# A change to a kernel

A Trainium2 kernel in Tile. Each change is traced through the code before it is run; then its result is given, and at the end why.

## The inputs

From the reference program:

~~~python
D_MODEL = 1024
BATCH = 1
SEQ = 128
DEPTH = 2
DEC_BATCH = 1
DEC_SEQ = 1024
PAST_LEN = 128
GRID_W = 64
HEAD_DIM = 64
N_ATT_HEADS = 4
ATT_WIDTH = N_ATT_HEADS * 2 * HEAD_DIM
N_FOURIER_GROUPS = 4
FOURIER_GROUP_DIM = 64
FOURIER_WIDTH = N_FOURIER_GROUPS * FOURIER_GROUP_DIM
N_GMLP_HEADS = 4
GMLP_HEAD_DIM = 64
GMLP_WIDTH = N_GMLP_HEADS * GMLP_HEAD_DIM
CHUNK = 128
MIX_WIDTH = ATT_WIDTH + FOURIER_WIDTH + GMLP_WIDTH
IN_WIDTH = 4 * ATT_WIDTH + 2 * FOURIER_WIDTH + 3 * GMLP_WIDTH
ROPE_THETA = 10000.0
DEEPNORM_ALPHA = (2.0 * DEPTH) ** 0.25
DEEPNORM_BETA = (8.0 * DEPTH) ** -0.25
LN_EPS = 1e-5
RMS_EPS = 1e-5
BLOCK_Q = 128
kernel_name = 'hybrid_diffattn_fnet_gmlp_flow_step'
_drawn_inputs = setup_inputs
def setup_inputs(seed: int = 0) -> dict:
    key = jax.random.key(seed)
    ks = jax.random.split(key, 20)
    f32 = jnp.float32
    def nrm(k, shape, s):
        return jax.random.normal(k, shape, f32) * s
    return {
        'x_prompt': nrm(ks[0], (BATCH, SEQ, D_MODEL), 1.0),
        'x_sample': nrm(ks[1], (DEC_BATCH, DEC_SEQ, D_MODEL), 1.0),
        'c': nrm(ks[2], (DEC_BATCH, D_MODEL), 1.0),
        'cache_k': nrm(ks[3], (DEC_BATCH, DEPTH, N_ATT_HEADS, PAST_LEN, 2 * HEAD_DIM), 1.0),
        'cache_v': nrm(ks[4], (DEC_BATCH, DEPTH, N_ATT_HEADS, PAST_LEN, 2 * HEAD_DIM), 1.0),
        'c_ctx': nrm(ks[5], (D_MODEL,), 1.0),
        'w_ada': nrm(ks[6], (DEPTH, D_MODEL, 3 * D_MODEL), D_MODEL ** -0.5),
        'b_ada': nrm(ks[7], (DEPTH, 3 * D_MODEL), 0.02),
        'w_in': nrm(ks[8], (DEPTH, D_MODEL, IN_WIDTH), D_MODEL ** -0.5),
        'w_out': nrm(ks[9], (DEPTH, MIX_WIDTH, D_MODEL), DEEPNORM_BETA * MIX_WIDTH ** -0.5),
        'lam_q1': nrm(ks[10], (DEPTH, HEAD_DIM), 0.1),
        'lam_k1': nrm(ks[11], (DEPTH, HEAD_DIM), 0.1),
        'lam_q2': nrm(ks[12], (DEPTH, HEAD_DIM), 0.1),
        'lam_k2': nrm(ks[13], (DEPTH, HEAD_DIM), 0.1),
        'subln_w': 1.0 + nrm(ks[14], (DEPTH, 2 * HEAD_DIM), 0.02),
        'fourier_w': nrm(ks[15], (DEPTH, N_FOURIER_GROUPS, FOURIER_GROUP_DIM, FOURIER_GROUP_DIM), FOURIER_GROUP_DIM ** -0.5),
        'gmlp_ws': nrm(ks[16], (DEPTH, N_GMLP_HEADS, CHUNK, CHUNK), CHUNK ** -0.5),
        'gmlp_bs': nrm(ks[17], (DEPTH, N_GMLP_HEADS, CHUNK), 0.02),
        'ln_g': 1.0 + nrm(ks[18], (DEPTH, D_MODEL), 0.02),
        'ln_b': nrm(ks[19], (DEPTH, D_MODEL), 0.02),
    }
def setup_inputs(seed=0):
    import zlib
    import numpy as np
    out = dict(_drawn_inputs(seed))
    spreads = {}
    factors = {'cache_k': 6.319,
     'cache_v': 5.984,
     'lam_q1': 8.0,
     'lam_k1': 8.0,
     'lam_q2': 5.034,
     'lam_k2': 4.164,
     'subln_w': 8.0,
     'gmlp_bs': 8.0}
    for name, (base, spread) in spreads.items():
        noise = np.random.default_rng([zlib.crc32(name.encode()), seed]).standard_normal(out[name].shape)
        drawn = base * np.exp(spread * noise) if base else spread * noise
        out[name] = __import__('jax').numpy.asarray(drawn.astype(out[name].dtype))
    for name, factor in factors.items():
        out[name] = (out[name] * factor).astype(out[name].dtype)
    return out
~~~

## The kernel

This version passes the check below. Parts that the changes do not touch are left out, as marked.

~~~python
import math
from contextlib import ExitStack
import numpy as np
import concourse.bass as bass
import concourse.tile as tile
from concourse import mybir
from concourse._compat import with_exitstack
F32 = mybir.dt.float32
F32R = mybir.dt.float32r
AF = mybir.ActivationFunctionType
ALU = mybir.AluOpType
AX = mybir.AxisListType
D = 1024
L = 2
H = 4
SEQ_S = 1024
SEQ_P = 128
NT = 9
TOK = 1152
CH = 384
KT = 8
ALPHA = (2.0 * L) ** 0.25
LN_EPS = 1e-5
RMS_EPS = 1e-5
LAM_INIT = [0.8 - 0.6 * math.exp(-0.3 * l) for l in range(L)]
SWAP = [k ^ 16 for k in range(32)]
PACE = 2
SHARE = [0.75, 1.25, 1, 1]
EARLY, LATE = 200, 0
MODS_POOL = (1, 4, 7)
MHEAD = 2
MFILL = 450
TAIL = 4
START_X = (1, 2, 0, 1, 1, 1, 1, 2)
START_W = (0, 0, 1, 2, 0, 0, 0, 0)
H_POOL = ()
AFF = 3
NACT = ()
NEARLY = 6
FILL = [1600, 1500, 1500, 2950]
U_Q, U_K, U_V, U_G, U_F, U_GF, U_U, U_VM, U_GM = 0, 4, 8, 12, 16, 18, 20, 22, 24
X_TAGS = {"wr": ("wraw", "woraw", "wada", "tabr", "mr", "ba"), "z": ("zz", "sh", "gt", "vT", "gmt", "gmg", "fot", "vs", "bd", "pqp", "ws", "kc", "vc", "Pp", "modacc"), "Q": ("Q", "bdr", "wsr", "h32"),
          "sq": ("sq", "wft", "dftp", "msq", "bds", "cb")}
X_BUFS = {"wr": 2, "z": 3, "Q": 2, "sq": 3, "X": 2}
X_TAGS = {n: t for t, names in X_TAGS.items() for n in names}
def f(ap):
    return ap.bitcast(F32)
@with_exitstack
def backbone_step(ctx, tc, xs, xp, cT, w_ada, b_ada, w_in, w_out, ckT, cv, lamv, wf, wsT, bsT,
                  ln_g, ln_b, cst, rope, dft, y_s, y_p, new_k, new_v):
    nc = tc.nc
    pe, dve, act, pool, sp = nc.tensor, nc.vector, nc.scalar, nc.gpsimd, nc.sync
    cp = ctx.enter_context(tc.tile_pool(name="cp", bufs=1))
    hp = ctx.enter_context(tc.tile_pool(name="hp", bufs=1))
    wp = ctx.enter_context(tc.tile_pool(name="wp", bufs=3))
    bp = ctx.enter_context(tc.tile_pool(name="bp", bufs=1))
    st = ctx.enter_context(tc.tile_pool(name="st", bufs=4))
    ps = ctx.enter_context(tc.tile_pool(name="ps", bufs=1, space=bass.MemoryType.PSUM))
    dr = ctx.enter_context(tc.tile_pool(name="dr", bufs=1, space=bass.MemoryType.DRAM))
    def psS(shape=(128, 3, 512), name="S"):
        return ps.tile(list(shape), F32, name=name, tag="S", bufs=2)
    def psM(shape=(128, 512), name="mm"):
        return ps.tile(list(shape), F32, name=name, tag="mm", bufs=2)
    def tW(shape, name="w", dt=F32R):
        return wp.tile(list(shape), dt, name=name, tag="W", bufs=3)
    def tX(shape, name="x", dt=F32):
        tag = X_TAGS.get(name, "X")
        return wp.tile(list(shape), dt, name=name, tag=tag, bufs=X_BUFS[tag])
    def tB(tag, shape, name, dt=F32R):
        return bp.tile(list(shape), dt, name=name, tag=tag, bufs=2)
    def tR(shape=(128, TOK), name="r", dt=F32):
        return bp.tile(list(shape), dt, name=name, tag="R", bufs=3)
    def tP(shape=(128, TOK), name="p", dt=F32):
        return bp.tile(list(shape), dt, name=name, tag="P", bufs=3)
    def tA(shape=(128, 2, NT, 256), name="a", dt=F32R):
        return bp.tile(list(shape), dt, name=name, tag="A", bufs=1)
    def small(shape, name, bufs=3, dt=F32):
        return st.tile(list(shape), dt, name=name, tag=name, bufs=bufs)
    cs = cp.tile([128, 256], F32, name="cs")
    sp.dma_start(cs, cst[:, 0:256])
    ident, onesm = cs[:, 0:128], cs[:, 128:256]
    rp = cp.tile([128, 2, SEQ_S], F32, name="rp")
    epsr = cp.tile([128, 1], F32, name="epsr")
    halfn = cp.tile([128, 1], F32, name="halfn")
    dve.memset(epsr, RMS_EPS)
    dve.memset(halfn, -0.5)
    sel2 = cp.tile([128, 2, 2], F32, name="sel2")
    dve.memset(sel2, 0.0)
    for c in range(2):
        dve.memset(sel2[:, c, c:c + 1], 1.0)
    csil = cp.tile([128, KT, 2], F32, name="csil")
    cb = tX([128, 34], "cb")
    modT = [cp.tile([128, 2, KT, 2], F32, name=f"modT{l}") for l in range(L)]
    gate_d = dr.tile([L, 2, D], F32, name="gate_d")
    x1_d = [dr.tile([128, D], F32, name=f"x1_{t}") for t in range(NT)]
    mix_d = [dr.tile([128, NT, 6, 128], F32, name=f"mix_{l}") for l in range(L)]
    neglam = cp.tile([128, L], F32, name="neglam")
    subs = cp.tile([128, L], F32, name="subs")
    qlo = [cp.tile([128, 2, 128], F32R, name=f"qlo{i}") for i in range(2)]
    qps = [cp.tile([128, 2, 128], F32, name=f"qp{i}") for i in range(2)]
    for t in qlo + qps:
        pool.memset(t if t.dtype == F32 else f(t), 0.0)
    def silu_c():
        sp.dma_start(cb, cT)
        c_in = cb[:, 0:16]
        e = tX([128, KT * 2], "gt")
        t = act.activation(e, c_in, AF.Tanh, scale=0.5)
        with tc.issue_after(t.ins):
            act.preload_act_table_set("natural_log_exp_and_others")
        dve.tensor_scalar(e, e, 0.5, 0.5, op0=ALU.mult, op1=ALU.add)
        c2 = csil.rearrange("p k c -> p (k c)")
        dve.tensor_tensor(c2, c_in, e, op=ALU.mult)
    def small_consts():
        lt = tB("K", [128, 512], "lamt", F32)
        sp.dma_start(lt, lamv.partition_broadcast(128))
        pr = tB("V", [128, 256], "lamp", F32)
        dve.tensor_tensor(pr, lt[:, 0:256], lt[:, 256:512], op=ALU.mult)
        s = tX([128, 4], "gt")
        dve.tensor_reduce(s, pr.rearrange("p (a d) -> p a d", a=4), axis=AX.X, op=ALU.add)
        act.activation(s, s, AF.Exp)
        for l in range(L):
            dve.scalar_tensor_tensor(neglam[:, l:l + 1], s[:, L + l:L + l + 1], -LAM_INIT[l], s[:, l:l + 1],
                                     op0=ALU.add, op1=ALU.subtract)
            dve.tensor_scalar(subs[:, l:l + 1], cb[:, 32 + l:33 + l], -0.5 * (1.0 - LAM_INIT[l]), None, op0=ALU.mult)
    def mods_bias(l, part):
        ba = tX([2, D], "ba")
        sp.dma_start(ba, b_ada[l, part * D:(part + 1) * D].partition_broadcast(2))
        return ba
    def mods_finish(l, part, acc, ba):
        for n in range(2):
            dve.tensor_tensor(ba[:, n * 512:(n + 1) * 512], acc[n], ba[:, n * 512:(n + 1) * 512], op=ALU.add)
        if part == 2:
            sp.dma_start(gate_d[l], ba)
            return
        pt = psM((128, KT, 2), "modt")
        for kt in range(KT):
            pe.transpose(pt[:, kt, :], ba[:, kt * 128:(kt + 1) * 128], ident[0:2, 0:2])
        if part == 1:
            dve.tensor_scalar(modT[l][:, 1], pt, 1.0, None, op0=ALU.add)
        else:
            dve.tensor_copy(modT[l][:, 0], pt)
    def mods(l, part):
        acc = [tX([128, D], "macc") for _ in range(2)]
        for kt in range(KT):
            w = tX([128, D], "wada")
            sp.dma_start(w, w_ada[l, kt * 128:(kt + 1) * 128, part * D:(part + 1) * D])
            for c in range(2):
                k = csil[:, kt, c:c + 1]
                if kt == 0:
                    dve.tensor_scalar(acc[c], w, k, None, op0=ALU.mult)
                elif c == 1 and kt in MODS_POOL:
                    act.activation(w, w, AF.Copy, scale=k)
                    pool.tensor_tensor(acc[c], acc[c], w, op=ALU.add)
                else:
                    dve.scalar_tensor_tensor(acc[c], w, k, acc[c], op0=ALU.mult, op1=ALU.add)
            yield 1000
        ba = mods_bias(l, part)
        mres = psS((2, 2, 512), "mres")
        for n in range(2):
            for c in range(2):
                pe.matmul(mres[:, n], lhsT=sel2[:, c], rhs=acc[c][:, n * 512:(n + 1) * 512], start=c == 0, stop=c == 1)
        mods_finish(l, part, [mres[:, n] for n in range(2)], ba)
        yield 1000
    def norm_stats(src, parts=2):
        bs = small([128, 4, 6], "bns", 2)[:, :parts]
        for i in range(parts):
            dve.bn_stats(bs[:, i], src[:, i * D // parts:(i + 1) * D // parts])
        mv = small([128, 2], "mv")
        dve.bn_aggr(mv, bs)
        rs = small([128, 2], "rs")
        dve.tensor_scalar(rs[:, 0:1], mv[:, 1:2], LN_EPS, None, op0=ALU.add)
        pool.tensor_tensor(rs[:, 1:2], rs[:, 0:1], halfn, op=ALU.pow)
        return mv[:, 0:1], rs[:, 1:2]
    def normalize(dst, src, on_act=False):
        mu, rstd = norm_stats(src)
        if on_act:
            nb = small([128, 1], "nb")
            dve.scalar_tensor_tensor(nb, mu, -1.0, rstd, op0=ALU.mult, op1=ALU.mult)
            act.activation(dst, src, AF.Identity, bias=nb, scale=rstd)
        else:
            dve.tensor_scalar(dst, src, mu, rstd, op0=ALU.subtract, op1=ALU.mult)
    x68 = []
    def load_x0(t):
        if t in (5, 6, 8):
            if t == 6:
                x68.append(tB("K", (128, 2, D), "x0", F32))
            xn = tX((128, D), "x0") if t == 5 else x68[0][:, t // 8]
        else:
            xn = (tR if t % 2 else tP)((128, D), "x0")
        sp.dma_start(xn, xp if t == 8 else xs[t * 128:(t + 1) * 128])
        return xn
    Hc = {}
    def new_h(c):
        Hc[c] = hp.tile([128, 2, KT, CH], F32R, name=f"H{c}", tag=f"H{c}", bufs=1)
    def make_h(l, t, xn):
        cnd = 1 if t == 8 else 0
        c, o = t // 3, (t % 3) * 128
        for half in range(2):
# ... lines 199 to 213 left out
            pool.tensor_tensor(lo, h32, f(hi), op=ALU.subtract)
    def make_h_pair(l, c, kp, xs3, h32):
        if c == 1 and kp % 2 == 0:
            pts = [psM((128, CH), "xt") for _ in range(2)]
# ... lines 218 to 236 left out
    def start(proj):
        raw = [hp.tile([128, 3, KT, 256], F32, name="wa", tag=f"H{c}", bufs=1) for c in (1, 2)]
# ... lines 239 to 244 left out
        def project(q):
            for kt in (2 * q, 2 * q + 1):
                for i in range(3):
                    for n, (a, b) in enumerate(((0, 0), (0, 1), (1, 0))):
                        pe.matmul(z[:, i, :CH], lhsT=proj.w[i][:, a, kt, :], rhs=Hc[0][:, b, kt, :],
                                  start=kt == 0 and n == 0, stop=kt == KT - 1 and n == 2)
# ... lines 251 to 297 left out
        for kp in range(4):
            make_h_pair(0, 2, kp, xn[6:9], h2[:, kp % 2])
    def load_unit(l, u, hi, lo, eng=pool, name="wraw"):
        raw = tX([128, KT, 128], name)
        sp.dma_start(raw, w_in[l, u].rearrange("p (k m) -> p k m", k=KT))
        act.activation(hi, raw, AF.Copy)
        eng.tensor_tensor(lo, raw, f(hi), op=ALU.subtract)
    def load_w128(l, u, name="wraw"):
        w = tW([128, 2, KT, 128], "w128")
        load_unit(l, u, w[:, 0], w[:, 1], name=name)
        return w
    def load_w256(l, u):
        whi, wlo = tW([128, KT, 256], "whi"), tW([128, KT, 256], "wlo")
        for j in range(2):
            load_unit(l, u + j, whi[:, :, j * 128:(j + 1) * 128], wlo[:, :, j * 128:(j + 1) * 128], dve if j else pool)
        return whi, wlo
    def mm_dims(w, c, late=None):
        z = psM((128, CH), "z")
        n = 0
        for kt in range(KT):
            for a, b in ((0, 0), (0, 1), (1, 0)):
                pe.matmul(z, lhsT=w[:, a, kt, :], rhs=Hc[c][:, b, kt, :], start=n == 0, stop=n == 23)
                n += 1
            if kt == 3 and late:
                late()
            yield 486
        return z
    def mm_tok(w, ts):
        z = psM((128, len(ts), 256), "zt")
        for i, t in enumerate(ts):
            c, o = t // 3, (t % 3) * 128
            n = 0
            for kt in range(KT):
                for a in range(2):
                    pe.matmul(z[:, i, :], lhsT=Hc[c][:, a, kt, o:o + 128],
                              rhs=w[0][:, kt, :], start=n == 0, stop=False)
                    n += 1
                yield 218
            for kt in range(KT):
                pe.matmul(z[:, i, :], lhsT=Hc[c][:, 0, kt, o:o + 128],
                          rhs=w[1][:, kt, :], start=False, stop=kt == KT - 1)
                if kt % 2:
                    yield 218
        return z
    def silu_to(dst, z, tmp):
        act.activation(tmp, z, AF.Exp, scale=-1.0)
        act.activation(tmp, tmp, AF.Ln, bias=1.0)
        act.activation(tmp, tmp, AF.Exp, scale=-1.0)
        dve.tensor_tensor(dst, z, tmp, op=ALU.mult)
    def rotate(z, c, scale, dst, prompt):
        n = CH if c < 2 else 256
        zz = tX([128, CH], "zz")
        sh = tX([128, CH], "sh")
        act.activation(zz, z, AF.Copy, scale=scale)
# ... lines 352 to 361 left out
    def split_k(K, sl, src):
        for m, a, b in ((0, 0, 64), (1, 64, 0)):
            act.activation(K[a:a + 64, m, sl], src[a:a + 64], AF.Copy)
            pool.tensor_tensor(K[b:b + 64, m, sl], src[a:a + 64], f(K[a:a + 64, m, sl]), op=ALU.subtract)
    res = {}
    class KUnit:
        def __init__(self, l, h):
            self.u = (l, U_K + h)
            self.l, self.h = l, h
        def begin(self):
            K = self.K = tB("K", [128, 2, TOK], "K")
            kp = self.kp = small([128, 128], "kp", 2)
            kc = tX([128, 128], "kc")
            sp.dma_start(kc, ckT[self.l, self.h])
            split_k(K, slice(SEQ_S, TOK), kc)
            res["k", self.l, self.h] = K, kp
        def chunk(self, c, z):
            r = rotate(z, c, 1.0, None, [(self.kp, slice(0, 128))])
            split_k(self.K, slice(c * CH, c * CH + r.shape[1]), r)
            if c == 2:
                sp.dma_start(new_k[self.l, self.h], self.kp)
    class QUnit:
        def __init__(self, l, h):
            self.u = (l, U_Q + h)
            self.key = ("q", l, h)
        def begin(self):
            self.r, self.p = tR(name="qr"), qps[self.key[2] % 2]
            res[self.key] = self.r, self.p
        def chunk(self, c, z):
            halves = [slice(64 * m, 64 * m + 64) for m in range(2)]
            rotate(z, c, 0.125, self.r, [(self.p[r, m], r) for m, r in enumerate(halves)])
    class VUnit:
        def __init__(self, l, h):
            self.u = (l, U_V + h)
            self.l, self.h = l, h
        def begin(self):
            V = self.V = tB("V", [128, 2, NT, 128], "V")
            self.vp = small([128, 128], "vp", 2)
            vc = tX([128, 128], "vc")
            sp.dma_start(vc, cv[self.l, self.h])
            act.activation(V[:, 0, 8], vc, AF.Copy)
            pool.tensor_tensor(V[:, 1, 8], vc, f(V[:, 0, 8]), op=ALU.subtract)
            res["v", self.l, self.h] = V, self.vp
        def chunk(self, c, z):
            vT = tX([128, CH], "vT")
            act.activation(vT, z, AF.Copy)
            return lambda: self.turn(c, vT)
        def turn(self, c, vT):
            V = self.V
            pt = psM((128, 3, 128), "vt")
            for j in range(3):
                pe.transpose(pt[:, j], vT[:, j * 128:(j + 1) * 128], ident)
            n = 3 if c < 2 else 2
            sl = slice(3 * c, 3 * c + n)
            act.activation(V[:, 0, sl], pt[:, :n], AF.Copy)
            if c == 2:
                act.activation(self.vp, pt[:, 2], AF.Copy)
                sp.dma_start(new_v[self.l, self.h], self.vp)
            dve.tensor_tensor(V[:, 1, sl], pt[:, :n], f(V[:, 0, sl]), op=ALU.subtract)
    class GUnit:
        def __init__(self, l, u, key):
            self.u = (l, u)
            self.key = key
        def begin(self):
            self.gs = res[self.key] = tR(name="gs")
        def chunk(self, c, z):
            silu_to(self.gs[:, c * CH:(c + 1) * CH], z, tX([128, CH], "gt"))
    finished = set()
    class Units:
        def __init__(self, units):
            self.units, self.w, self.loaded = units, {}, 0
        def load_to(self, i, name="wraw"):
            while self.loaded <= min(i, len(self.units) - 1):
                self.w[self.loaded] = load_w128(*self.units[self.loaded].u, name)
                self.loaded += 1
        def gen(self, which, together=False, chunks=(0, 1, 2)):
            late = None
            for g in ([which] if together else [[i] for i in which]):
                self.load_to(g[-1])
                if chunks[0] == 0:
                    for i in g:
                        self.units[i].begin()
                for c in chunks:
                    for i in g:
                        z = yield from mm_dims(self.w[i], c, late)
                        with tc.high_priority(offset=LATE):
                            late = self.units[i].chunk(c, z)
                        if c == chunks[0] and i == g[0]:
                            self.load_to(g[-1] + 1)
                        yield 0
                for i in g if chunks[-1] == 2 else ():
                    del self.w[i]
                    finished.add(self.units[i].u)
            if late:
                late()
    class Stream:
        def __init__(self, *gens):
            self.gens, self.debt = list(gens), 0.0
        def fill(self, ns):
            self.debt += ns
            while self.gens and self.debt > 0:
                try:
                    self.debt -= next(self.gens[0])
                except StopIteration:
                    self.gens.pop(0)
            if not self.gens:
                self.debt = 0.0
        def until(self, *units):
            while self.gens and not finished.issuperset(units):
                self.debt = 0.0
                self.fill(1)
        def drain(self):
            self.fill(float("inf"))
            self.debt = 0.0
    def softmax_diff(l, p1, p2, zz, name):
        rz = small([128, 2], "rz")
        dve.reciprocal(rz, zz)
        pool.tensor_scalar(p2, p2, rz[:, 1:2], neglam[:, l:l + 1], op0=ALU.mult, op1=ALU.mult)
        return dve.scalar_tensor_tensor(p1, p1, rz[:, 0:1], p2, op0=ALU.mult, op1=ALU.add)
    def square_o(o, n):
        sq = tX([128, 256], "sq")
        act.activation(sq[:, :n], o, AF.Square)
        return sq
    def finish_o(l, o, ms, sq, n, gs, sl):
        pe.matmul(ms, lhsT=onesm, rhs=sq[:, :n], start=True, stop=True)
        dve.scalar_tensor_tensor(gs[:, sl], o, subs[:, l:l + 1], gs[:, sl], op0=ALU.mult, op1=ALU.mult)
        m = tX([128, 256], "msq")[:, :n]
        act.activation(m, ms, AF.Identity, bias=epsr)
        act.activation(sq[:, :n], m, AF.Ln)
        act.activation(sq[:, :n], sq[:, :n], AF.Exp, scale=-0.5)
        pool.tensor_tensor(m, m, sq[:, :n], op=ALU.mult)
        pool.tensor_tensor(m, m, sq[:, :n], op=ALU.mult)
        pool.tensor_tensor(gs[:, sl], gs[:, sl], sq[:, :n], op=ALU.mult)
        dve.scalar_tensor_tensor(gs[:, sl], m, 3.0, gs[:, sl], op0=ALU.subtract, op1=ALU.mult)
    class Head:
        def __init__(self, l, h):
            self.l, self.h = l, h
            (self.K, self.kp), (self.qr, self.qp) = (res.pop((n, l, h)) for n in "kq")
        def begin_values(self):
            (self.V, self.vp), self.gs = (res.pop((n, self.l, self.h)) for n in "vg")
        def pack(self, p):
            qr, qs = self.qr, slice(p * 256, p * 256 + 256)
            Q = self.Q = tX([128, 2, 256], "Q", F32R)
            act.activation(Q[0:64, 0], qr[0:64, qs], AF.Copy)
            act.activation(Q[64:128, 0], qr[0:64, qs], AF.Copy)
            act.activation(Q[64:128, 1], qr[64:128, qs], AF.Copy)
            act.activation(Q[0:64, 1], qr[64:128, qs], AF.Copy)
            return Q
        def low(self, i, Q):
            ql = slice((i % 2) * 128, (i % 2) * 128 + 128)
            for m in range(2):
                r = slice(64 * m, 64 * m + 64)
                pool.tensor_tensor(qlo[i % 2][r, m], self.qr[r, i * 128:(i + 1) * 128], f(Q[r, m, ql]), op=ALU.subtract)
        def score(self, Q, i, m, zz):
            S, K = psS(), self.K
            ql = slice((i % 2) * 128, (i % 2) * 128 + 128)
            for e, q in enumerate((Q[:, m, ql], qlo[i % 2][:, m])):
                for n in range(3):
                    pe.matmul(S[:, n, :CH], lhsT=q, rhs=K[:, m, n * CH:(n + 1) * CH], start=e == 0, stop=e == 1)
            nm = small([128, 1], "nm", 4)
            dve.tensor_reduce(nm, S[:, :, :CH], axis=AX.XY, op=ALU.max, negate=True)
            P = tP(name="P")
            act.activation(P.rearrange("p (c k) -> p c k", c=3), S[:, :, :CH], AF.Exp, bias=nm,
                           accum_out=zz[:, m:m + 1])
            return P
        def transpose(self, i, a):
            if i % 2 == 0:
                self.A = tA()
            T = psS((128, 3, 4, 128), "T")
            ql = slice((i % 2) * 128, (i % 2) * 128 + 128)
            for kt in range(NT):
                pe.transpose(T[:, kt // 3, kt % 3, :], a[:, kt * 128:(kt + 1) * 128], ident)
            hi = self.A[:, 0, :, ql].rearrange("p (c k) q -> p c k q", c=3)
            lo = self.A[:, 1, :, ql].rearrange("p (c k) q -> p c k q", c=3)
            act.activation(hi, T[:, :, 0:3], AF.Copy)
            dve.tensor_tensor(lo, T[:, :, 0:3], f(hi), op=ALU.subtract)
        def values(self, p):
            pv = psS((128, 2, 256), "pv")
            for kt in range(NT):
                for e, (a, b) in enumerate(((0, 0), (0, 1), (1, 0))):
                    pe.matmul(pv[:, 0, :], lhsT=self.V[:, a, kt, :], rhs=self.A[:, b, kt, :],
                              start=kt == 0 and e == 0, stop=kt == 8 and e == 2)
            sq = square_o(pv[:, 0], 256)
            return lambda: finish_o(self.l, pv[:, 0], pv[:, 1], sq, 256, self.gs, slice(p * 256, (p + 1) * 256))
        def store(self):
            sp.dma_start(mix_d[self.l][:, :, self.h, :], self.gs.rearrange("p (t k) -> p t k", t=NT))
        def prompt(self):
            l = self.l
            nm = small([128, 2], "nmp", 2)
            zz = small([128, 2], "zzp", 2)
            P = tX([128, 2, 128], "Pp")
            for m in range(2):
                S = psM((128, 128), "sp")
                pe.matmul(S, lhsT=self.qp[:, m], rhs=self.kp, start=True, stop=True)
                dve.tensor_reduce(nm[:, m:m + 1], S, axis=AX.X, op=ALU.max, negate=True)
                act.activation(P[:, m], S, AF.Exp, bias=nm[:, m:m + 1], accum_out=zz[:, m:m + 1])
                yield 0.5 * PACE
            softmax_diff(l, P[:, 0], P[:, 1], zz, "p")
            yield 0.5 * PACE
            pt = psM((128, 128), "atp")
            pe.transpose(pt, P[:, 0], ident)
            aT = P[:, 1]
            act.activation(aT, pt, AF.Copy)
            yield 0.5 * PACE
            pv = psM((128, 2, 128), "pvp")
            pe.matmul(pv[:, 0], lhsT=self.vp, rhs=aT, start=True, stop=True)
            sq = square_o(pv[:, 0], 128)
            yield 0.5 * PACE
            finish_o(l, pv[:, 0], pv[:, 1], sq, 128, self.gs, slice(SEQ_S, TOK))
    def attention(l, fill):
        hd = Qn = None
        turn = None
        done = None
        side = Stream()
        for n in range(8 * H + 2):
            h, i = min(n // 8, H - 1), n % 8
            if n < 8 * H:
                if i == 0:
                    fill.until((l, U_K + h), (l, U_Q + h), (l, U_V + h))
                    hd = Head(l, h)
                    Qn = hd.pack(0)
                    hd.low(0, Qn)
                if i % 2 == 0:
                    Q = Qn
                zz = small([128, 2], "zz2", 4)
                with tc.high_priority(offset=EARLY):
                    p1 = hd.score(Q, i, 0, zz)
                if i < 7:
                    hd.low(i + 1, Qn)
                with tc.high_priority(offset=EARLY):
                    side.fill(1)
                yield h, 0
                with tc.high_priority(offset=EARLY):
                    p2 = hd.score(Q, i, 1, zz)
                if i % 2 == 0 and i < 6:
                    Qn = hd.pack(i // 2 + 1)
                with tc.high_priority(offset=EARLY):
                    side.fill(1)
                yield h, 1
            if done:
                if done[1] == 0:
                    fill.until((l, U_G + done[0].h))
                    done[0].begin_values()
                with tc.high_priority(offset=EARLY):
                    finish = done[0].values(done[1])
                with tc.high_priority(offset=EARLY):
                    side.fill(1)
                yield h, 2
                with tc.high_priority(offset=EARLY):
                    finish()
                if done[1] == 0:
                    side.gens.append(done[0].prompt())
                if done[1] == 3:
                    with tc.high_priority(offset=EARLY):
                        side.drain()
                    done[0].store()
                done = None
            if turn:
# ... lines 620 to 623 left out
                    done = th, ti // 2
                turn = None
                with tc.high_priority(offset=EARLY):
                    side.fill(1)
                yield h, 3
            if n < 8 * H:
                with tc.high_priority(offset=EARLY):
                    softmax_diff(l, p1, p2, zz, "s")
                turn = hd, i, p1
    TG = [[0, 1], [2, 3], [4, 5], [6, 7], [8]]
    def local_u(l):
        ug = res["u", l] = tB("V", [128, NT, 256], "ug", F32)
        w = load_w256(l, U_U)
        for ts in TG:
            z = yield from mm_tok(w, ts)
            act.activation(ug[:, ts[0]:ts[-1] + 1], z, AF.Copy)
        w = load_w256(l, U_GM)
        for ts in TG:
            z = yield from mm_tok(w, ts)
            t = tX([128, 2, 256], "gmt")[:, :len(ts)]
            g = tX([128, 2, 256], "gmg")[:, :len(ts)]
            silu_to(g, z, t)
            sl = ug[:, ts[0]:ts[-1] + 1]
            pool.tensor_tensor(sl, sl, g, op=ALU.mult)
    def local_vm(l):
        vm = res["vm", l] = tB("K", [128, NT, 256], "vm", F32)
        w = load_w256(l, U_VM)
        for ts in TG:
            z = yield from mm_tok(w, ts)
            n = len(ts) * H
            v = vm[:, ts[0]:ts[-1] + 1]
            act.activation(v, z, AF.Copy)
            mv = small([128, 2 * H, 2], "mvv", 2)
            rs = small([128, 2 * H], "rsv", 2)
            for i in range(n):
                b6 = small([128, 6], "b6", 4)
                dve.bn_stats(b6, v[:, i // H, (i % H) * 64:(i % H) * 64 + 64])
                dve.bn_aggr(mv[:, i], b6)
            dve.tensor_scalar(rs[:, :n], mv[:, :n, 1], LN_EPS, None, op0=ALU.add)
            pool.tensor_tensor(rs[:, :n], rs[:, :n], halfn.to_broadcast([128, n]), op=ALU.pow)
            yield 0
            for i in range(n):
                sl = v[:, i // H, (i % H) * 64:(i % H) * 64 + 64]
                dve.tensor_scalar(sl, sl, mv[:, i, 0:1], rs[:, i:i + 1], op0=ALU.subtract, op1=ALU.mult)
    def local_f(l):
        ff = [tX((128, 4, 256), "ff") for _ in range(2)]
        fp = [small([128, 128], n, 2) for n in ("vp", "kp")]
        res["f", l] = ff, fp
        w = load_w256(l, U_F)
        for ts in TG:
            z = yield from mm_tok(w, ts)
            t = ts[0] % 4
            if ts[0] == 8:
                for j in range(2):
                    act.activation(fp[j], z[:, 0, j * 128:(j + 1) * 128], AF.Copy)
            else:
                act.activation(ff[ts[0] // 4][:, t:t + 2], z, AF.Copy)
    def local_gmlp(l):
        ug, vm = (res.pop((n, l)) for n in ("u", "vm"))
        bs = small([128, H], "bs", 1)
        sp.dma_start(bs, bsT[l])
        vr = tA((128, 2, NT, 256), "vr")
        for j in range(2):
            cj = slice(j * 128, (j + 1) * 128)
            ws = tX([128, 2, 128], "ws")
            sp.dma_start(ws, wsT[l, :, 2 * j:2 * j + 2])
            wsr = tX([128, 2, 2, 128], "wsr", F32R)
            split(wsr[:, 0], wsr[:, 1], ws)
            split(vr[:, 0, :, cj], vr[:, 1, :, cj], vm[:, :, cj], dve if j else pool)
            mg = tP((128, NT, 128), "mg")
            for hh in range(2):
                h = 2 * j + hh
                ch = slice(h * 64, (h + 1) * 64)
                for t0, t1 in ((0, 5), (5, 9)):
                    s = psS((128, t1 - t0, 64), "sg")
                    for n, (a, b) in enumerate(((0, 0), (0, 1), (1, 0))):
                        pe.matmul(s, lhsT=wsr[:, a, hh, :], rhs=vr[:, b, t0:t1, ch], start=n == 0, stop=n == 2)
                    dve.scalar_tensor_tensor(mg[:, t0:t1, hh * 64:(hh + 1) * 64], s, bs[:, h:h + 1],
                                             ug[:, t0:t1, ch], op0=ALU.add, op1=ALU.mult)
                    yield 400
            mt = tP((128, NT, 128), "mt")
            pt = psS((128, 3, 4, 128), "mtt")
            for t in range(NT):
                pe.transpose(pt[:, t // 3, t % 3], mg[:, t], ident)
            act.activation(mt.rearrange("p (a t) k -> p a t k", a=3), pt[:, :, 0:3], AF.Copy)
            sp.dma_start(mix_d[l][:, :, 4 + j, :], mt)
            yield 1000
    def split(hi, lo, src, eng=None):
        act.activation(hi, src, AF.Copy)
        (eng or pool).tensor_tensor(lo, src, f(hi), op=ALU.subtract)
    def fourier_weights(l, j):
        wt = tX([128, 64], "wft")
        sp.dma_start(wt, wf[l, j])
        bd = tX([128, 2, 128], "bd")
        pool.memset(bd, 0.0)
        pw = psS((128, 2, 64), "pw")
        bds = tX([128, 2, 128], "bds")
        sp.dma_start(bds, cst[:, 256:512].rearrange("p (q k) -> p q k", q=2))
        for q in range(2):
            pe.matmul(pw[:, q], lhsT=bds[:, q], rhs=wt, start=True, stop=True)
        for g in range(2):
            r = slice(64 * g, 64 * g + 64)
            dve.tensor_copy(bd[r, :, 64 * g:64 * g + 64], pw[r])
        bdr = tX([128, 2, 2, 128], "bdr", F32R)
        split(bdr[:, 0], bdr[:, 1], bd)
        return bdr
    def fourier_tables(l, eo, tab):
        for hf in range(2):
            raw = tX((128, 2, 512), "tabr")
            sp.dma_start(raw, dft[eo, hf].rearrange("p (a n) -> p a n", a=2))
            sl = slice(2 * hf, 2 * hf + 2)
            split(tab[0][:, sl], tab[1][:, sl], raw, dve if hf else pool)
    PASSES = ((0, 0), (0, 1), (1, 0))
    def fourier_prepare(l):
        ff, fp = res.pop(("f", l))
        tab = {1: (tB("K", [128, 4, 512], "tabk"), tB("V", [128, 4, 512], "tabv"))}
        fourier_tables(l, 1, tab[1])
        yield 0
        fo, bdr = [], []
        for j in range(2):
            cj = slice(j * 128, (j + 1) * 128)
            w = tW((128, 4, 4, 128), "fo")
            fo.append(w)
            for eo, op in ((1, ALU.subtract), (0, ALU.add)):
                t = tX((128, 4, 128), "fot")
                dve.tensor_tensor(t, ff[0][:, :, cj], ff[1][:, :, cj], op=op)
                split(w[:, 2 * eo], w[:, 2 * eo + 1], t, pool if eo else dve)
            yield 0
        for j in range(2):
            bdr.append(fourier_weights(l, j))
            yield 0
        ta = tA((128, 2, 4, 512), "taba")
        tab[0] = ta[:, 0], ta[:, 1]
        fourier_tables(l, 0, tab[0])
        res["four", l] = fo, bdr, tab, fp
        yield 0
    def local_fourier(l):
        gsf = [res.pop(("gf", l, j)) for j in range(2)]
        fo, bdr, tab, fp = res.pop(("four", l))
        dftp = tX((128, 256), "dftp")
        sp.dma_start(dftp, cst[:, 512:768])
        for j in range(2):
            cj = slice(j * 128, (j + 1) * 128)
            w, bd = fo[j], bdr[j]
            PQ = tW((128, 2, 2, 2, 256), "PQ")
            F = res["F", l, j] = tR(name="F")
# ... lines 770 to 803 left out
            U = uv[:, 0].rearrange("p (e k) -> p e k", e=2)
# ... lines 805 to 812 left out
    def load_w_out(l):
        wo = {}
        def load(kt, hi, lo):
            raw = tX((128, D), "woraw")
            sp.dma_start(raw, w_out[l, kt * 128:(kt + 1) * 128, :])
            split(hi, lo, raw, dve if kt in (1, 2, 3) else pool)
            wo[kt] = hi, lo
# ... lines 820 to 822 left out
        h2 = hp.tile([128, 6, D], F32R, name="wo2", tag="H2", bufs=1)
# ... lines 824 to 829 left out
    MIX = (0, 1, 2, 3, 6, 7, 4, 5)
    def load_mix(l, t, first=False):
        mr = tX((128, 6, 128), "mr0" if first else "mr")
        sp.dma_start(mr, mix_d[l][:, t])
        mx = hp.tile([128, 2, KT, 128], F32R, name="mx0", tag="H1", bufs=1) if first else tW((128, 2, KT, 128), "mx")
        split(mx[:, 0, 0:6], mx[:, 1, 0:6], mr, dve if t == 8 else pool)
        return mx
    def out_proj(l, wo, mx):
        gate = tR((128, D), "gate")
        ln = tB("K", [128, 2, D], "ln", F32)
        lng, lnb = ln[:, 0], ln[:, 1]
        sp.dma_start(gate, gate_d[l, 0:1, :].partition_broadcast(128))
        sp.dma_start(lng, ln_g[l:l + 1].partition_broadcast(128))
        sp.dma_start(lnb, ln_b[l:l + 1].partition_broadcast(128))
        F = [res.pop(("F", l, j)) for j in range(2)]
        for t in (0, 1, 2, 3, 4, 5, 8, 6, 7):
# ... lines 846 to 855 left out
            for n in range(nc_):
                z = psM((128, w), "y")
                ns = slice(n * w, (n + 1) * w)
                i = 0
                for k, kt in enumerate(MIX):
                    for a, b in PASSES:
                        pe.matmul(z, lhsT=mx[:, a, k, :], rhs=wo[kt][b][:, ns], start=i == 0, stop=i == 23)
                        i += 1
                dve.tensor_tensor(r[:, ns], z, gate[:, ns], op=ALU.mult)
# ... lines 865 to 868 left out
            if last:
                mu, rstd = norm_stats(r, nc_)
                for ns in (slice(0, 512), slice(512, D)):
                    dve.scalar_tensor_tensor(r[:, ns], r[:, ns], mu, lng[:, ns], op0=ALU.subtract, op1=ALU.mult)
                for ns in (slice(0, 512), slice(512, D)):
                    dve.scalar_tensor_tensor(r[:, ns], r[:, ns], rstd, lnb[:, ns], op0=ALU.mult, op1=ALU.add)
                    sp.dma_start(y_s[t * 128:(t + 1) * 128, ns], r[:, ns])
                continue
            normalize(r, r, on_act=True)
            pool.tensor_tensor(r, r, lng, op=ALU.mult)
            dve.tensor_tensor(r, r, lnb, op=ALU.add)
            if l + 1 < L:
                sp.dma_start(x1_d[t], r)
                normalize(x, r, on_act=True)
                if t // 3 not in Hc:
                    new_h(t // 3)
                make_h(l + 1, t, x)
            else:
                sp.dma_start(y_p if t == 8 else y_s[t * 128:(t + 1) * 128], r)
    def projection(l):
        units = []
        for h in range(H):
            units += [KUnit(l, h), VUnit(l, h), QUnit(l, h), GUnit(l, U_G + h, ("g", l, h))]
        return Units(units)
    silu_c()
    proj = projection(0)
    start(proj)
    for l in range(L):
        if l:
            proj = projection(l)
        fill = Stream(proj.gen(range(0, 3), together=True, chunks=(0, 1, 2) if l else (2,)), proj.gen(range(3, 4 * H)),
                      local_vm(l), local_u(l), local_f(l))
        extra = [mods(l, 2)] + ([mods(l + 1, 0), mods(l + 1, 1)] if l + 1 < L else [])
        extra = Stream(*extra)
        with tc.manual_schedule(engines={mybir.EngineType.PE}):
            for n, (h, step) in enumerate(attention(l, fill)):
                fill.fill(FILL[h] * SHARE[step])
                if h >= MHEAD:
                    extra.fill(MFILL)
        extra.drain()
        fill.drain()
        post = Stream(local_gmlp(l), fourier_prepare(l))
        fill.gens.append(Units([GUnit(l, U_GF + j, ("gf", l, j)) for j in range(2)]).gen(range(2)))
        fill.fill(1000)
        while fill.gens:
            post.fill(700)
            fill.fill(1500)
        post.drain()
        Hc.clear()
        Stream(local_fourier(l)).drain()
        out_proj(l, load_w_out(l), load_mix(l, 0, first=True))
def _constants():
    g = np.arange
    cst = np.zeros((128, 768), np.float32)
    cst[:, 0:128] = np.eye(128)
    cst[:, 128:256] = 1.0 / 128
    a = 2 * np.pi * (np.outer(g(64), g(64)) % 64) / 64
    for i in range(2):
        s = slice(64 * i, 64 * i + 64)
        cst[s, 256 + 64 * i:320 + 64 * i] = np.cos(a)
        cst[s, 384 + 64 * i:448 + 64 * i] = -np.sin(a)
    a = 2 * np.pi * (np.outer(g(128), g(128)) % 128) / 128
    cst[:, 512:640] = np.cos(a) / math.sqrt(128 * 64)
    cst[:, 640:768] = np.sin(a) / math.sqrt(128 * 64)
    inv = (np.float32(10000.0) ** (-g(16, dtype=np.float32) / np.float32(16))).astype(np.float32)
    tok = g(SEQ_S)
    rope = np.zeros((128, 2, SEQ_S), np.float32)
    for p in range(128):
        ax, half, fr = (p % 64) // 32, (p % 32) // 16, p % 16
# ... lines 938 to 952 left out
def kernel(**inputs):
# ... lines 954 to 977 left out
    }
    outs = {"y_s": (SEQ_S, D), "y_p": (SEQ_P, D), "new_k": (L, H, 128, SEQ_P), "new_v": (L, H, SEQ_P, 128)}
    arrays = {f"in_{k}_dram": np.ascontiguousarray(v) for k, v in arrays.items()}
    nc = bacc.Bacc("TRN2", target_bir_lowering=False, num_devices=1, dynamic_dma_scratch_size=1024)
    args = [nc.dram_tensor(k, v.shape, mybir.dt.from_np(v.dtype), kind="ExternalInput").ap()
            for k, v in arrays.items()]
    args += [nc.dram_tensor(f"out_{k}_dram", s, F32, kind="ExternalOutput").ap() for k, s in outs.items()]
# ... lines 985 to 990 left out
~~~

## The check

Each version is built for the chip and then run in the instruction-level simulator with its race detector on. The run must end, and the outputs must be finite and agree with the reference within bounds. A version can fail by a data race, a semaphore race, a deadlock, NaN or inf, wrong values, a read of memory that it has not written, or a refusal by the build. The simulator fills memory that was never written with NaN and refuses most reads of bytes that still belong to an earlier tile. Tile gives a tile its slot at its first write; tiles of one tag take their slots in the order in which the code first writes them, while other ready work may be reordered; a deadlock over slots is found when the kernel is built.

## Change 1, to the kernel above

~~~diff
--- before.py
+++ after.py
@@ -28,8 +28,8 @@
 SHARE = [0.75, 1.25, 1, 1]
 EARLY, LATE = 200, 0
 MODS_POOL = (1, 4, 7)
-MHEAD = 2
-MFILL = 450
+MHEADS = (0, 1)
+MFILL = 480
 TAIL = 4
 START_X = (1, 2, 0, 1, 1, 1, 1, 2)
 START_W = (0, 0, 1, 2, 0, 0, 0, 0)
@@ -37,9 +37,9 @@
 AFF = 3
 NACT = ()
 NEARLY = 6
-FILL = [1600, 1500, 1500, 2950]
+FILL = [2450, 2450, 1600, 1700]
 U_Q, U_K, U_V, U_G, U_F, U_GF, U_U, U_VM, U_GM = 0, 4, 8, 12, 16, 18, 20, 22, 24
-X_TAGS = {"wr": ("wraw", "woraw", "wada", "tabr", "mr", "ba"), "z": ("zz", "sh", "gt", "vT", "gmt", "gmg", "fot", "vs", "bd", "pqp", "ws", "kc", "vc", "Pp", "modacc"), "Q": ("Q", "bdr", "wsr", "h32"),
+X_TAGS = {"wr": ("wraw", "woraw", "wada", "tabr", "mr", "ba"), "z": ("zz", "sh", "gt", "vT", "gmt", "gmg", "fot", "vs", "bd", "pqp", "ws", "kc", "vc", "Pp", "modacc", "vg", "fg"), "Q": ("Q", "bdr", "wsr", "h32"),
           "sq": ("sq", "wft", "dftp", "msq", "bds", "cb")}
 X_BUFS = {"wr": 2, "z": 3, "Q": 2, "sq": 3, "X": 2}
 X_TAGS = {n: t for t, names in X_TAGS.items() for n in names}
@@ -60,7 +60,7 @@
     def psS(shape=(128, 3, 512), name="S"):
         return ps.tile(list(shape), F32, name=name, tag="S", bufs=2)
     def psM(shape=(128, 512), name="mm"):
-        return ps.tile(list(shape), F32, name=name, tag="mm", bufs=2)
+        t_=ps.tile(list(shape), F32, name=name, tag="mm", bufs=2); print("MM",t_.tensor.name if hasattr(t_,"tensor") else t_); return t_
     def tW(shape, name="w", dt=F32R):
         return wp.tile(list(shape), dt, name=name, tag="W", bufs=3)
     def tX(shape, name="x", dt=F32):
@@ -93,6 +93,8 @@
     modT = [cp.tile([128, 2, KT, 2], F32, name=f"modT{l}") for l in range(L)]
     gate_d = dr.tile([L, 2, D], F32, name="gate_d")
     x1_d = [dr.tile([128, D], F32, name=f"x1_{t}") for t in range(NT)]
+    f_d = [dr.tile([128, NT, 256], F32, name=f"f_{l}") for l in range(L)]
+    vm_d = [dr.tile([128, NT, 256], F32, name=f"vm_{l}") for l in range(L)]
     mix_d = [dr.tile([128, NT, 6, 128], F32, name=f"mix_{l}") for l in range(L)]
     neglam = cp.tile([128, L], F32, name="neglam")
     subs = cp.tile([128, L], F32, name="subs")
@@ -434,7 +436,7 @@
             while self.loaded <= min(i, len(self.units) - 1):
                 self.w[self.loaded] = load_w128(*self.units[self.loaded].u, name)
                 self.loaded += 1
-        def gen(self, which, together=False, chunks=(0, 1, 2)):
+        def gen(self, which, together=False, chunks=(0, 1, 2), ahead=99):
             late = None
             for g in ([which] if together else [[i] for i in which]):
                 self.load_to(g[-1])
@@ -447,7 +449,7 @@
                         with tc.high_priority(offset=LATE):
                             late = self.units[i].chunk(c, z)
                         if c == chunks[0] and i == g[0]:
-                            self.load_to(g[-1] + 1)
+                            self.load_to(min(g[-1] + 1, ahead))
                         yield 0
                 for i in g if chunks[-1] == 2 else ():
                     del self.w[i]
@@ -645,13 +647,13 @@
             silu_to(g, z, t)
             sl = ug[:, ts[0]:ts[-1] + 1]
             pool.tensor_tensor(sl, sl, g, op=ALU.mult)
-    def local_vm(l):
-        vm = res["vm", l] = tB("K", [128, NT, 256], "vm", F32)
+    def local_vm(l, then):
         w = load_w256(l, U_VM)
+        then()
         for ts in TG:
             z = yield from mm_tok(w, ts)
             n = len(ts) * H
-            v = vm[:, ts[0]:ts[-1] + 1]
+            v = tX([128, 2, 256], "vg")[:, :len(ts)]
             act.activation(v, z, AF.Copy)
             mv = small([128, 2 * H, 2], "mvv", 2)
             rs = small([128, 2 * H], "rsv", 2)
@@ -665,19 +667,27 @@
             for i in range(n):
                 sl = v[:, i // H, (i % H) * 64:(i % H) * 64 + 64]
                 dve.tensor_scalar(sl, sl, mv[:, i, 0:1], rs[:, i:i + 1], op0=ALU.subtract, op1=ALU.mult)
-    def local_f(l):
+            sp.dma_start(vm_d[l][:, ts[0]:ts[-1] + 1], v)
+    def load_vm(l):
+        vm = res["vm", l] = tB("K", [128, NT, 256], "vm", F32)
+        sp.dma_start(vm, vm_d[l])
+        yield 0
+    def load_f(l):
         ff = [tX((128, 4, 256), "ff") for _ in range(2)]
         fp = [small([128, 128], n, 2) for n in ("vp", "kp")]
+        for i in range(2):
+            sp.dma_start(ff[i], f_d[l][:, 4 * i:4 * i + 4])
+            sp.dma_start(fp[i], f_d[l][:, 8, i * 128:(i + 1) * 128])
         res["f", l] = ff, fp
+        yield 0
+    def local_f(l, then):
         w = load_w256(l, U_F)
+        then()
         for ts in TG:
             z = yield from mm_tok(w, ts)
-            t = ts[0] % 4
-            if ts[0] == 8:
-                for j in range(2):
-                    act.activation(fp[j], z[:, 0, j * 128:(j + 1) * 128], AF.Copy)
-            else:
-                act.activation(ff[ts[0] // 4][:, t:t + 2], z, AF.Copy)
+            fg = tX([128, 2, 256], "fg")[:, :len(ts)]
+            act.activation(fg, z, AF.Copy)
+            sp.dma_start(f_d[l][:, ts[0]:ts[-1] + 1], fg)
     def local_gmlp(l):
         ug, vm = (res.pop((n, l)) for n in ("u", "vm"))
         bs = small([128, H], "bs", 1)
@@ -896,15 +906,19 @@
     for l in range(L):
         if l:
             proj = projection(l)
-        fill = Stream(proj.gen(range(0, 3), together=True, chunks=(0, 1, 2) if l else (2,)), proj.gen(range(3, 4 * H)),
-                      local_vm(l), local_u(l), local_f(l))
+        fill = Stream(proj.gen(range(0, 3), together=True, chunks=(0, 1, 2) if l else (2,)),
+                      proj.gen(range(3, 7), ahead=6), local_f(l, lambda: proj.load_to(7)),
+                      proj.gen(range(7, 11), ahead=10), local_vm(l, lambda: proj.load_to(11)),
+                      proj.gen(range(11, 4 * H)), load_vm(l), load_f(l), local_u(l))
         extra = [mods(l, 2)] + ([mods(l + 1, 0), mods(l + 1, 1)] if l + 1 < L else [])
         extra = Stream(*extra)
         with tc.manual_schedule(engines={mybir.EngineType.PE}):
             for n, (h, step) in enumerate(attention(l, fill)):
                 fill.fill(FILL[h] * SHARE[step])
-                if h >= MHEAD:
+                if h in MHEADS:
                     extra.fill(MFILL)
+                else:
+                    extra.drain()
         extra.drain()
         fill.drain()
         post = Stream(local_gmlp(l), fourier_prepare(l))
~~~

### Trace

1. Diff in order.
- `MHEADS=(0,1)`, `MFILL=480`, `FILL=[2450,2450,1600,1700]`: pacing of PE filler between attention steps.
- `X_TAGS`: "vg", "fg" join tag z (3 slots).
- `psM`: same tile, tag mm, `bufs=2`, plus a print.
- `f_d`, `vm_d`: new DRAM tiles [128,9,256].
- `gen(..., ahead=99)`: caps the weight prefetch (tag W, 3 slots).
- `local_vm`, `local_f`: results go through z-tag tiles to DRAM; `load_vm` (tag K) and `load_f` (tags X, vp, kp) read them back.
- Stream order: units 3-6, f, units 7-10, vm, units 11-15, load_vm, load_f, u. The extras run in heads 0-1 and are then drained.

2. New operands. `act.activation(fg, z, AF.Copy)` reads PSUM and writes SBUF; the DMAs are fp32 SBUF to DRAM and back. `vg`/`fg` need 2 KiB, as `gmt` does. For ts=[8], `f_d[:, 8:9]` receives one tile. `load_f` reads 0:4, 4:8 and 8 in two halves, all written by the five groups. Closed.

3. Tag W. At unit 6, `min(7,6)` prefetches nothing; `load_w256` takes two slots and `proj.load_to(7)` the third, after unit 6's matmuls are issued. Unit 8 then follows f's weights. The same holds for 10/vm/11. No cycle here.

4. Filler position, needed for every slot question. `mm_dims` yields 8*486=3888 per chunk, 11664 per unit. `mm_tok` yields 12*218=2616 per token tile, 23544 for nine. With zero at the start of unit 3:
- units 3-6 end at 46656
- f ends at 70200
- unit 7 ends at 81864
- unit 8 (K2) ends at 93528
- unit 9 (V2) ends at 105192
- unit 10 (Q2) ends at 116856
- vm ends at 140400
- unit 15 ends at 198720

The `until` at n=0 leaves debt 1-486, so the target is 1 plus the sum of later fills. Steps per n below 32: 0 and 1 always, 3 from n=1, 2 at n=3,5,7 and so on. Shares: n0 is 2, n1 3, n2 3, n3 4, n4 3, n5 4, n6 3, n7 4, so head 0 has 26 and head 1 has 28. Lines 620-623 are partly left out; the visible `done = th, ti // 2` and the pairing of A by `i % 2` give `done` after odd ti.

5. Tags K, V, R. K2 begins at 81864; the end of head 0 is 63701, so K0's last score is already issued. V2 begins at 93528; the last `values` of head 0 is at n=9 step 2, near 75951. `qr2` begins at 105192, after the store of gs0 at n=9. For `ug`, V2 must be free: its last values is at n=25 step 2, with position near 195556 after the forced catch-up at n=24, before 198720. All close.

6. X slots. `macc` and `ff` share tag X. The mods are all issued by `extra.drain()` at the first step of head 2, long before `load_f` at 198720. Closed.

7. Extras in PSUM. Call 9 of each mods generator holds the matmuls. Calls made after s steps are ceil(0.48 s): call 9 is at s=17 (n=5 step 1), call 18 at s=36 (n=10 step 3), and call 27 in the drain at n=16 step 0. Is `pv` of tag S held across any of these? It is held only at step 2. Closed.

8. Tag mm has two slots and three users on PE: z, `vt` from `VUnit.turn`, and the prompt tiles. Which are held across a yield? In `prompt`, `pv = psM(..."pvp")` is written, then `yield`; only afterwards does `finish_o` issue `pe.matmul(ms, ...)` into `pv[:, 1]` and read it. So pvp holds its slot over one filler call, and its release needs a later PE instruction.

9. When is that call? The prompt is appended at n=8h+3 after `finish()`. Each `side.fill(1)` advances one part, as a part yields 0.5*PACE=1. Part 1 comes at n=8h+3 step 3, parts 2, 3 and 4 at n=8h+4 steps 0, 1 and 3, and part 5 (pvp) at n=8h+5 before `yield h, 0`. Part 6 comes before `yield h, 1`. The window is one fill of 0.75*FILL[h].

10. Does a `vt` fall in it? `late()` runs at `kt == 3` of the next chunk, 1458 after that chunk's start, while its z is mid-accumulation. Head 0: shares before n=5 are 15, target 36751. V1 ends at 34992, so its last vt is at 36450, which is below 36751. It is issued just before pvp, and its readers are ACT and DVE. It passes by 301.

11. Head 1, n=13: shares before are 26+3+4+3+4+3=43, target 43*2450+1=105351. The `until` calls at n=8 and n=11 find their units finished (46656 < 63701; 81864 < 93101), so no debt reset. Since 105192 < 105351, the first kt of Q2 chunk 0 is already issued: its z holds one mm slot. Then pvp of head 1 takes the other. The window fill raises the target to 107188.5. V2's last vt stands at 106650, and 107188.5-106650=538.5 is positive, so `late()` is called here.

12. State at that transpose: z of Q2 has kt 0-2 issued, and its remaining matmuls come after `late()`. pvp awaits `finish_o`, whose PE matmul comes after this fill. `vt` is the third mm tile, with two slots. `tc.manual_schedule(engines={PE})` keeps PE in written order, so neither later matmul can pass the transpose. Nothing on ACT or DVE can free either slot.

13. Would the earlier pacing hit the same window? Catch-up at n=8 sets the target to 46657; n=13 gives 72157 to 73282, while V2's first vt would be at 69984+3888+1458=75330. It missed; the new FILL and the inserted local_f move it in.

14. Forecast: the slot cycle in tag mm at head 1 of layer 0 follows from fixed counts, independent of timing, and is found at build. No other fault comes before it; the DRAM detour itself looks sound. A deadlock is expected.

Verdict before the run: it deadlocks (chance of passing: 5 in 100).

### Result

The version deadlocked.

~~~text
DeadlockException: Deadlock detected!
Tile bs_12471 (needed by I-12472, InstDMACopy from kernel.py::694) is waiting for a slot of tag 'bs' (without tag= or offset=, a tile's tag is its name) of pool 'st' (bufs=1); all of that tag's slots are held by bs_5774.
Tile ff_4780 (needed by I-4784, InstDMACopy from kernel.py::679) is waiting for a slot of tag 'X' of pool 'wp' (bufs=2); all of that tag's slots are held by macc_2542, macc_2543.
Tile vt_2827 (needed by I-2828, InstMatmult from kernel.py::415) is waiting for a slot of tag 'mm' of pool 'ps' (bufs=2); all of that tag's slots are held by pvp_2814, z_2792.
Tile w128_3031 (needed by I-3034, InstActivation from kernel.py::305) is waiting for a slot of tag 'W' of pool 'wp' (bufs=3); all of that tag's slots are held by w128_2654, whi_3021, wlo_3022.
Tile wraw_3757 (needed by I-3758, InstDMACopy from kernel.py::304) is waiting for a slot of tag 'wr' of pool 'wp' (bufs=2); all of that tag's slots are held by ba_3452, wraw_3032.
If the tiles on a line above must be live at the same time, raise bufs= for their tag or give some of them another tag.
  line 999, in kernel: with tile.TileContext(nc, schedule_with_timeline_sim=True) as tc:
~~~

## Trying a fix

Steps 8, 11 and 12 found it: vt_2827 of tag mm waits on pvp_2814 and z_2792. A repair must put finish_o's ms matmul before any filler; dropping the yield after square_o does so wherever pacing puts the window, and keeps the new FILL.

~~~diff
--- before.py
+++ after.py
@@ -569,5 +569,4 @@
             pe.matmul(pv[:, 0], lhsT=self.vp, rhs=aT, start=True, stop=True)
             sq = square_o(pv[:, 0], 128)
-            yield 0.5 * PACE
             finish_o(l, pv[:, 0], pv[:, 1], sq, 128, self.gs, slice(SEQ_S, TOK))
     def attention(l, fill):
~~~

With the yield gone, PE writes the ms matmul straight after the pvp matmul, so pvp frees through ACT, Pool and DVE alone while z keeps its slot; sp and atp tiles never needed a later PE instruction. The prompt ends one part earlier and takes no new memory. Filler positions stay as counted. The remaining risk is a second fault hidden behind the first, in left-out lines or in the readback tiles of tags K, X, vp and kp. Chance of passing: 82 in 100.

The patched version passed the check.

The run confirms that the build orders all slots and that the outputs agree; it was not run on a chip. The patch cures the fault, with change 1 kept whole, and gives up the filler between the pvp and ms matmuls. The cause's "must" is too strong: by the code, a tile of its own for `ms` would also free pvp. "ACT, Pool and DVE" overstates: only ACT and DVE read pvp after the ms matmul.

## Why change 1 failed

A slot comes free only after every access to its tile, and PE keeps written order inside `tc.manual_schedule`; both follow from the code and the message. No filler may therefore ask for a third `mm` tile while two wait on later PE work. The same `pvp` lines and yield stood in the original kernel. There the pacing and unit order kept V2's vt out of head 1's window.

On a chip. The build stops while the instructions are being ordered, so no program exists and nothing reaches a chip.

The trace in hindsight. The forecast was right. Steps 8 to 12 decided it. The counts that decide hold: head 0 has 26 shares, 43 precede n=13, the window adds 0.75\*2450 = 1837.5, and vt falls at 105192+1458 = 106650.

Step 8 is false in "three users on PE: z, `vt` from `VUnit.turn`, and the prompt tiles": `modt` in `mods_finish` is a fourth. It falls at n=10 step 3 and n=16 step 0, outside the pvp windows, so the result stands. Step 12 is false in "z of Q2 has kt 0-2 issued": `mm_dims` issues the matmuls of kt 3 before it calls `late()`, so kt 0-3 are issued and kt 4-7 stand behind the transpose, which leaves z just as open.

The later fills, the slots in K, V, R and X and the DRAM detour are borne out in the simulator by the patched version, which passes with them unchanged. Step 4 inferred `done` from partly left-out lines; the result agrees.

To carry over. When filler pacing or unit order changes around PE work kept in written order, list every tile of a shared tag, in PSUM or SBUF, that stays held across a yield with a later PE access, and count whether the filler can ask for one slot too many inside that window.
